# A change to a kernel

A Trainium2 kernel in raw Bass. Each change is traced through the code before it is run; then its result is given, and at the end why.

## The inputs

From the reference program:

~~~python
D_MODEL = 2048
BATCH = 1
SEQ = 256
DEPTH = 2
GRID_W = 64
CTX_LEN = 256
ROT_DIM = 64
ROPE_THETA = 10000.0
EPS = 1e-6
BLOCK_Q = 128
MLA_HEADS = 6
MLA_NOPE = 128
MLA_ROPE = ROT_DIM
MLA_V = 128
MLA_Q_RANK = 512
MLA_KV_RANK = 256
NA_HEADS = 5
NA_DIM = 128
WIN_H = 8
WIN_W = 16
DIFF_HEADS = 5
DIFF_QK = ROT_DIM
DIFF_V = 2 * DIFF_QK
MLA_W = MLA_HEADS * MLA_V
NA_W = NA_HEADS * NA_DIM
DIFF_W = DIFF_HEADS * DIFF_V
MIX = MLA_W + NA_W + DIFF_W
IN_SIZES = (MLA_Q_RANK, MLA_KV_RANK, MLA_ROPE,
            NA_W, NA_W, NA_W,
            DIFF_HEADS * 2 * DIFF_QK, DIFF_HEADS * 2 * DIFF_QK, DIFF_W,
            MIX)
IN_WIDTH = int(sum(IN_SIZES))
IN_SPLITS = tuple(int(s) for s in np.cumsum(IN_SIZES)[:-1])
kernel_name = 'hybrid_mla_natten_diff_dit'
_drawn_inputs = setup_inputs
def setup_inputs(seed: int = 0) -> dict:
    key = jax.random.key(seed)
    ks = jax.random.split(key, 20)
    def nrm(k, shape, s):
        return jax.random.normal(k, shape, jnp.float32) * s
    L, D = DEPTH, D_MODEL
    return {
        'x': nrm(ks[0], (BATCH, SEQ, D), 1.0),
        'c': nrm(ks[1], (BATCH, D), 1.0),
        'ctx': nrm(ks[2], (BATCH, CTX_LEN, D), 1.0),
        'c_ctx': nrm(ks[3], (D,), 1.0),
        'w_ada': nrm(ks[4], (L, D, 3 * D), 0.5 * D ** -0.5),
        'b_ada': nrm(ks[5], (L, 3 * D), 0.01),
        'norm_pre': 1.0 + nrm(ks[6], (L, D), 0.02),
        'norm_post': 1.0 + nrm(ks[7], (L, D), 0.02),
        'w_in': nrm(ks[8], (L, D, IN_WIDTH), D ** -0.5),
        'mla_q_norm': 1.0 + nrm(ks[9], (L, MLA_Q_RANK), 0.02),
        'mla_kv_norm': 1.0 + nrm(ks[10], (L, MLA_KV_RANK), 0.02),
        'w_uq': nrm(ks[11], (L, MLA_Q_RANK, MLA_HEADS * (MLA_NOPE + MLA_ROPE)), MLA_Q_RANK ** -0.5),
        'w_ukv': nrm(ks[12], (L, MLA_KV_RANK, MLA_HEADS * (MLA_NOPE + MLA_V)), MLA_KV_RANK ** -0.5),
        'na_rpb': nrm(ks[13], (L, NA_HEADS, 2 * WIN_H - 1, 2 * WIN_W - 1), 0.1),
        'diff_lq1': nrm(ks[14], (L, DIFF_QK), 0.1),
        'diff_lk1': nrm(ks[15], (L, DIFF_QK), 0.1),
        'diff_lq2': nrm(ks[16], (L, DIFF_QK), 0.1),
        'diff_lk2': nrm(ks[17], (L, DIFF_QK), 0.1),
        'diff_subln': 1.0 + nrm(ks[18], (L, DIFF_V), 0.02),
        'w_out': nrm(ks[19], (L, MIX, D), MIX ** -0.5),
    }
def setup_inputs(seed=0):
    import zlib
    import numpy as np
    out = dict(_drawn_inputs(seed))
    spreads = {}
    factors = {'norm_pre': 4.555,
     'norm_post': 6.424,
     'mla_q_norm': 8.0,
     'mla_kv_norm': 8.0,
     'na_rpb': 8.0,
     'diff_subln': 7.524}
    for name, (base, spread) in spreads.items():
        noise = np.random.default_rng([zlib.crc32(name.encode()), seed]).standard_normal(out[name].shape)
        drawn = base * np.exp(spread * noise) if base else spread * noise
        out[name] = __import__('jax').numpy.asarray(drawn.astype(out[name].dtype))
    for name, factor in factors.items():
        out[name] = (out[name] * factor).astype(out[name].dtype)
    return out
~~~

## The kernel

This version passes the check below. Parts that the changes do not touch are left out, as marked.

~~~python
import math
from contextlib import ExitStack
import numpy as np
import concourse.bass as bass
from concourse import mybir
F32 = mybir.dt.float32
F32R = mybir.dt.float32r
ALU = mybir.AluOpType
ACT = mybir.ActivationFunctionType
AX = mybir.AxisListType
P = 128
D = 2048
KT = D // P
CTX = 256
SEQ = 256
TOK = CTX + SEQ
LAT = slice(CTX, TOK)
LAYERS = 2
GRID_W = 64
ROT = 64
THETA = 10000.0
EPS = 1e-6
MLA_H, NA_H, DIFF_H = 6, 5, 5
HEADS = MLA_H + NA_H + DIFF_H
NOPE, ROPE = 128, 64
Q_RANK, KV_RANK = 512, 256
RPB_R, RPB_C = 15, 31
WIN_W = 16
NEG = -1.0e30
C_CQ = 0
C_CKV = Q_RANK
C_KR = C_CKV + KV_RANK
C_NA = C_KR + ROPE
C_DIFF = C_NA + 3 * NA_H * P
C_G = C_DIFF + 3 * DIFF_H * P
IN_W = C_G + HEADS * P
T_ID, T_REV, T_ROT, T_ONE = 0, 128, 256, 384
T_COS, T_SIN, T_MASK, T_SEL = 512, 768, 1024, 1088
T_W = 1090
V_C, V_PRE, V_POST, V_QN, V_KVN, V_SUB, V_N = 0, 32, 64, 96, 104, 108, 110
ADA_UNITS = 3 * D // 512
ADA_FIRST = 2 * D // 512
START_TILES = 4 * ADA_FIRST
LATE = LAYERS * ADA_UNITS - ADA_FIRST
HALVES = 8
PRE_TILES = 7
LAYER_TILES = PRE_TILES + 2 * MLA_H + 4 * NA_H + 4 * DIFF_H + KT
HEAD_TILES = 4
def tables():
# ... lines 50 to 65 left out
    t[:, T_COS:T_COS + SEQ] = np.tile(np.cos(ang), (2, 1))
    t[:, T_SIN:T_SIN + SEQ] = np.tile(np.sin(ang), (2, 1))
# ... lines 68 to 76 left out
    def __init__(self, first, i=0, per=4):
        self.n = first + per * i
        self.split = first % 2
        if first < START_TILES:
            self.raw, self.round = first % 4, first // 4 + (per // 4) * i
        else:
            self.raw, self.round = first % 2, START_TILES // 4 + (first - START_TILES) // 2 + (per // 2) * i
        self.first, self.i, self.per = first, i, per
    def ahead(self, k):
        return Tile(self.first + k, self.i, self.per)
# ... lines 87 to 101 left out
    def bank(self, key, name):
        return self.plan[key][4][name][0]
    def before(self, key, name, i=0):
        uses, _, step, _, at = self.plan[key]
        b, u, _ = at[name]
        return uses[b] + u + step[b] * i
    def filled(self, key, name, i=0):
        _, fills, _, step, at = self.plan[key]
        b, _, f = at[name]
        return fills[b] + f + 1 + step[b] * i
def head_groups(kind, L, j=0):
# ... lines 113 to 132 left out
def score_banks(kind, L):
    if kind == "diff":
        s = [("s_lat0a", 2), ("s_lat0b", 3), ("s_lat1a", 4), ("s_lat1b", 2)]
        return s + ([("s_ctxa", 3), ("s_ctxb", 4)] if L == 0 else [])
    s = [("s_lat0", 2), ("s_lat1", 3)]
    return s + ([("s_ctx", 4)] if L == 0 else [])
# ... lines 139 to 143 left out
    for L in range(LAYERS):
# ... lines 145 to 155 left out
def backbone(nc, table, x, c, ctx_in, c_ctx, w_ada, b_ada, norm_pre, norm_post, w_in, mla_q_norm, mla_kv_norm,
# ... lines 157 to 159 left out
    with stack:
        sem_names = []
        def sem(name):
            sem_names.append(name)
            return stack.enter_context(nc.semaphore(name))
        base = (nc.sbuf_base + 63) // 64 * 64
        KB = 1024
        def at(name, shape, off, dt=F32):
            return nc.alloc_sbuf_tensor_at(name, shape, dt, offset=base + off)
        Z = at("residual_mixed_out", [P, KT, TOK], 0)
# ... lines 170 to 208 left out
        tmp = at("tmp", [P, 4, TOK], off)
        lamr = at("lam_rows", [P, LAYERS * 4, DIFF_QK_], off)
        off += 8 * KB
        rs = at("rstd", [P, TOK], off)
        off += 2 * KB
        vcol = at("vec_cols", [P, V_N], off)
# ... lines 215 to 218 left out
        A = at("scale_cols", [P, LAYERS, KT, 2], off)
        off += 256
        G = at("gate_cols", [P, LAYERS, KT, 2], off)
# ... lines 222 to 249 left out
        ps = [stack.enter_context(nc.psum_tensor(f"bank{b}", [P, 512], F32)) for b in range(8)]
        spill = nc.dram_tensor("residual_spill", [P, KT, TOK], F32, kind="Internal").ap()
# ... lines 252 to 261 left out
        lam_loaded = sem("lam_loaded")
# ... lines 263 to 282 left out
        chi = sem("chi")
        hlo = sem("hlo")
        clo = sem("clo")
        cnorm = sem("cnorm")
# ... lines 287 to 307 left out
        def qcols(L):
            return slice(0, TOK) if L == 0 else LAT
        def act_halves(L):
            return (1, 0) if L == 0 else (1,)
        def mod_groups(L):
            return [(slice(0, TOK), (0, 1))] if L == 0 else [(LAT, (1,)), (slice(0, CTX), (0,))]
        mod0 = [0, KT]
        def row_groups(L):
            return (0, 1, 2) if L == 0 else (0, 1)
        def score_names(kind, L, r):
            nm = ("s_lat0", "s_lat1", "s_ctx")[r]
            return [nm + "a", nm + "b"] if kind == "diff" else [nm]
        def late_unit(kind, i=0):
            return {"pre": (0, 0, ADA_FIRST), "mla": (i + 1, 0, i + ADA_FIRST + 1), "na": (i + 4, 1, i),
                    "diff": (i + 9, 1, i + 5), "out": (i + 13, 1, i + 9)}[kind]
        block = stack.enter_context(nc.Block())
        @block.sync
        def _(sp):
            def load(t, src, dst):
                if t.first >= START_TILES + 2:
                    sp.wait_ge(lo_done, t.n - 1)
                elif t.first >= 4 or not isinstance(t.n, int):
                    sp.wait_ge(lo_done, t.n - 3)
                sp.dma_start(dst, src).then_inc(raw_loaded[t.raw], 16)
            def slot(t, c):
                return raw[:, t.raw, :].rearrange("p (k c) -> p k c", c=c)
            def w_cols(w, L, col):
                return w[L].rearrange("(k p) n -> p k n", p=P)[:, :, col]
            sp.dma_start(tab[:, :], table).then_inc(tab_loaded, 16)
            rows = [(V_C, c.rearrange("a (r p) -> (a r) p", p=P)), (V_C + 16, c_ctx.rearrange("(r p) -> r p", p=P)),
                    (V_PRE, norm_pre.rearrange("l (r p) -> (l r) p", p=P)),
                    (V_POST, norm_post.rearrange("l (r p) -> (l r) p", p=P)),
                    (V_QN, mla_q_norm.rearrange("l (r p) -> (l r) p", p=P)),
                    (V_KVN, mla_kv_norm.rearrange("l (r p) -> (l r) p", p=P)), (V_SUB, diff_subln)]
            sp.dma_start(brows[:, :], b_ada.rearrange("l (r p) -> (l r) p", p=P)).then_inc(vec_loaded, 16)
            for r0, src in rows:
                sp.dma_start(vrows[r0:r0 + src.shape[0], :], src).then_inc(vec_loaded, 16)
            sp.dma_start(xin[:, 0:2, :], ctx_in[0].rearrange("(b p) d -> p b d", p=P)).then_inc(x_loaded, 16)
            sp.dma_start(xin[:, 2:4, :], x[0].rearrange("(b p) d -> p b d", p=P)).then_inc(x_loaded, 16)
            for t in range(4):
                load(Tile(t), ada_src(w_ada, 0, t, 0), slot(Tile(t), 512))
            for L in range(LAYERS):
                for k, v in enumerate((diff_lq1, diff_lk1, diff_lq2, diff_lk2)):
                    src = bass.AP(v.tensor, L * DIFF_QK_, [[0, P], [1, DIFF_QK_]])
                    sp.dma_start(lamr[:, 4 * L + k, :], src).then_inc(lam_loaded, 16)
            for t in range(4):
                load(Tile(4 + t), ada_src(w_ada, 0, t, D), slot(Tile(4 + t), 512))
            with sp.Fori(1, ADA_FIRST // 2) as i:
                for j in range(2):
                    for t in range(4):
                        tl = Tile(4 * j + t, i, 8)
                        load(tl, ada_src(w_ada, 0, t, 512 * i + D * j), slot(tl, 512))
            for L in range(LAYERS):
                for t in range(PRE_TILES):
                    tl = Tile(first[L] + t)
                    load(tl, w_cols(w_in, L, slice(P * t, P * t + P)), slot(tl, P))
                with sp.Fori(0, MLA_H // 2) as i:
                    for j in range(2):
                        tl = Tile(mla0[L] + 2 * j, i)
                        sp.wait_ge(lo_done, tl.n - 1)
                        uq = w_uq[L].rearrange("(k p) n -> p k n", p=P)[:, :, bass.ds((2 * i + j) * (NOPE + ROPE), NOPE + ROPE)]
                        ukv = w_ukv[L].rearrange("(k p) n -> p k n", p=P)[:, :, bass.ds((2 * i + j) * 256, 256)]
                        sp.dma_start(raw[:, tl.raw, 768:1280].rearrange("p (k c) -> p k c", c=256), ukv).then_inc(ukv_loaded, 16)
                        sp.wait_ge(ukv_loaded, 16 * (L * MLA_H + j + 1) + 32 * i)
                        sp.dma_start(raw[:, tl.raw, 0:768].rearrange("p (k c) -> p k c", c=192), uq).then_inc(raw_loaded[tl.raw], 16)
                        tg = tl.ahead(1)
                        load(tg, w_cols(w_in, L, bass.ds(C_G + P * (2 * i + j), P)), slot(tg, P))
                with sp.Fori(0, NA_H) as i:
                    tl = Tile(na0[L], i)
                    for k, col in enumerate((C_NA, C_NA + NA_H * P, C_NA + 2 * NA_H * P, C_G + MLA_H * P)):
                        load(tl.ahead(k), w_cols(w_in, L, bass.ds(col + P * i, P)), slot(tl.ahead(k), P))
                    sp.wait_ge(tile_used, tl.n + 1)
                    for s in range(2):
                        src = bass.AP(na_rpb.tensor, L * NA_H * RPB_R * RPB_C + (5 - s) * RPB_C - 48 + i * (RPB_R * RPB_C),
                                      [[1, 64], [RPB_C, 6], [1, GRID_W]])
                        dst = bt[64 * s:64 * s + 64, :].rearrange("p (r c) -> p r c", c=GRID_W)
                        sp.dma_start(dst, src).then_inc(rpb_loaded, 16)
                with sp.Fori(0, DIFF_H) as i:
                    tl = Tile(diff0[L], i)
# ... lines 387 to 392 left out
            for g in range(8):
                q, blk = g // 2, g % 2
                sp.wait_ge(o_ready, g + 1)
                sp.dma_start(out[0, P * blk:P * blk + P, 512 * q:512 * q + 512],
                             oout[:, blk, 512 * q:512 * q + 512]).then_inc(stored, 16)
            sp.wait_ge(stored, 16 * 8)
        @block.gpsimd
        def _(pool):
            def load_half(unit, m):
                number, L, u = unit
                if not isinstance(number, int) or 8 * number + m >= 2:
                    pool.wait_ge(ada_added, 4 * (HALVES * number + m - 1))
                else:
                    pool.wait_ge(lo_done, START_TILES)
                src = w_ada[L].rearrange("(k p) n -> p k n", p=P)[:, 2 * m:2 * m + 2, bass.ds(512 * u, 512)]
                pool.dma_start(araw[:, m % 2, :].rearrange("p (k c) -> p k c", c=512), src).then_inc(half_loaded[m % 2], 16)
            pool.wait_ge(tab_loaded, 16)
            m = 0
            for L in range(LAYERS):
                for cols, _ in mod_groups(L):
                    for t in range(KT):
                        pool.wait_ge(hhi, m + 1)
                        nc.gpsimd.tensor_tensor(hl[:, t, cols], tmp[:, m % 4, cols], hh[:, t, cols].bitcast(F32),
                                                ALU.subtract).then_inc(hlo, 1)
                        m += 1
                if L == 0:
# ... lines 419 to 442 left out
        def _(act):
            def bank_of(key, name):
                b = banks.bank(key, name)
                return b, ps[b]
            def wait_filled(key, name, i=0):
                b = banks.bank(key, name)
                act.wait_ge(filled[b], banks.filled(key, name, i))
                return b
            def split_hi(t):
                act.wait_ge(raw_loaded[t.raw], 16 * (t.round + 1))
                if not isinstance(t.n, int) or t.n >= 2:
                    act.wait_ge(tile_used, t.n - 1)
                nc.scalar.activation(wh[:, t.split, :], raw[:, t.raw, :], ACT.Copy).then_inc(hi_done, 1)
            act.wait_ge(filled[0], banks.filled("vec", "vt"))
            nc.scalar.activation(tmp[:, 3, 0:32], ps[0][:, 0:32], ACT.Exp, scale=-1.0).then_inc(c_exp, 1)
            act.wait_ge(lam_dot, LAYERS)
            nc.scalar.activation(lexp, ldot, ACT.Exp).then_inc(lam_exp, 1)
            items = dict(xsq=0, ysq=0, root=0, mod=0, ylo=0, c=0, back=0, xnew=0)
            def squares(src, cols):
                k = items["xsq"]
                if k >= 3:
                    act.wait_ge(sq_used, k - 2)
                nc.scalar.activation(sqx[:, k % 3, cols], src, ACT.Square).then_inc(xsq_ready, 1)
                items["xsq"] = k + 1
            def take_root(cols):
                items["root"] += 1
                act.wait_ge(ms_ready, items["root"])
                nc.scalar.activation(rs[:, cols], rs[:, cols], ACT.Sqrt).then_inc(root_ready, 1)
            def modulated_hi(cols):
                for t in range(KT):
                    m = items["mod"]
                    act.wait_ge(hval, m + 1)
                    nc.scalar.activation(hh[:, t, cols], tmp[:, m % 4, cols], ACT.Copy).then_inc(hhi, 1)
                    items["mod"] = m + 1
            def new_squares(cols):
                for t in range(KT):
                    items["xnew"] += 1
                    act.wait_ge(xnew, items["xnew"])
                    squares(Z[:, t, cols], cols)
# ... lines 482 to 506 left out
            def ada_columns(number, key, name):
                act.wait_ge(ada_summed, number + 1)
                b, bank = bank_of(key, name)
                nc.scalar.activation(ada_flat[:, bass.ds(4 * number + 2 * KT, 4), :], bank[:, 0:8].rearrange("p (u s) -> p u s", s=2),
                                     ACT.Copy).then_inc(emptied[b], 1)
            def head(kind, L, i, j, tq, tg, H, D_no):
                key, s = (kind, L), str(j)
                Q = qcols(L)
                scale = {"mla": (NOPE + ROPE) ** -0.5, "na": P ** -0.5, "diff": ROT ** -0.5}[kind]
                def exps(r):
                    act.wait_ge(max_done[r], H + 1)
                    for m, name in enumerate(score_names(kind, L, r)):
                        b, bank = bank_of(key, name + s)
                        if r < 2:
                            nc.scalar.activation(probs[:, m, r, :], bank[:, :], ACT.Exp, bias=nmx[:, m, r, 0:1],
                                                 accum_out=sm[:, m, r, 0:1]).then_inc(emptied[b], 1)
                        else:
                            for t in range(2):
                                e = nc.scalar.activation(probs[:, m, r, 256 * t:256 * t + 256], bank[:, 256 * t:256 * t + 256],
                                                         ACT.Exp, bias=nmx[:, m, r, t:t + 1], accum_out=sm[:, m, r, t:t + 1])
                            e.then_inc(emptied[b], 1)
                if kind == "mla":
                    b = wait_filled(key, "qn" + s, i)
                    nc.scalar.activation(qk[:, 0, Q], ps[b][:, Q], ACT.Copy, scale=scale).then_inc(emptied[b], 1)
                    b = wait_filled(key, "qr" + s, i)
                    nc.scalar.activation(qr[0:64, Q], ps[b][0:64, Q], ACT.Copy, scale=scale).then_inc(emptied[b], 1)
                    b = wait_filled(key, "kn" + s, i)
                    nc.scalar.activation(qk[:, 1, :], ps[b][:, :], ACT.Copy).then_inc(emptied[b], 1)
                    act.wait_ge(tile_used, tq.n + 1)
                    b, bank = bank_of(key, "v" + s)
                    nc.scalar.activation(vT[:, :], bank[:, :], ACT.Copy).then_inc(emptied[b], 1)
                    if L == 0 and j == 0:
                        ada_columns(late_unit(kind, i)[0] - 1, key, "ac0")
# ... lines 540 to 542 left out
                else:
                    act.wait_ge(tile_used, tq.n + 1)
                    b, bank = bank_of(key, "q" + s)
                    nc.scalar.activation(qk[:, 0, Q], bank[:, Q], ACT.Copy, scale=scale).then_inc(emptied[b], 1)
                    split_hi(tq.ahead(2))
                    if L == 0:
                        ada_columns(late_unit(kind, i)[0] - 1, key, "ac0")
                    act.wait_ge(tile_used, tq.ahead(1).n + 1)
                    b, bank = bank_of(key, "k" + s)
                    nc.scalar.activation(qk[:, 1, :], bank[:, :], ACT.Copy).then_inc(emptied[b], 1)
                    split_hi(tq.ahead(3))
                    for r in row_groups(L):
                        exps(r)
                    act.wait_ge(tile_used, tq.ahead(2).n + 1)
                    b, bank = bank_of(key, "v" + s)
                    nc.scalar.activation(vT[:, :], bank[:, :], ACT.Copy).then_inc(emptied[b], 1)
                    split_hi(tq.ahead(4))
                for r in row_groups(L):
# ... lines 561 to 563 left out
                    else:
                        dst, src = ptc[:, :, :], ps[b][:, :].rearrange("p (k q) -> p k q", q=CTX)
                    nc.scalar.activation(dst, src, ACT.Copy).then_inc(emptied[b], 1)
                if kind == "diff":
                    b = wait_filled(key, "o" + s, i)
                    nc.scalar.activation(sq[1][:, Q], ps[b][:, Q], ACT.Square).then_inc(dsq_ready, 1)
                    act.wait_ge(emptied[6], banks.before(key, "ss" + s, i) + 1)
                    nc.scalar.activation(rs[:, Q], rs[:, Q], ACT.Sqrt).then_inc(droot_ready, 1)
                split_hi(tg.ahead(2))
                b7 = "rot" + s if kind != "na" else "o" + s
# ... lines 574 to 578 left out
            for L in range(LAYERS):
                key = ("pre", L)
                Q = qcols(L)
                def pre_tile(t):
                    tl = Tile(first[L] + t)
                    act.wait_ge(tile_used, tl.n + 1)
                    b, bank = bank_of(key, f"t{t}")
                    if t < 6:
                        cols = Q if t < 4 else slice(0, TOK)
                        dst = cqraw[:, t, cols] if t < 4 else kvraw[:, t - 4, cols]
                        squares(bank[:, cols], cols)
                        nc.scalar.activation(dst, bank[:, cols], ACT.Copy).then_inc(emptied[b], 1)
                    else:
                        nc.scalar.activation(kr[:, :], bank[:, :], ACT.Copy).then_inc(emptied[b], 1)
                    split_hi(tl.ahead(2))
                if L == 0:
# ... lines 595 to 597 left out
                else:
                    pre_tile(0)
                    take_root(slice(0, CTX))
                    new_squares(slice(0, CTX))
                    pre_tile(1)
                    take_root(slice(0, CTX))
                    modulated_hi(slice(0, CTX))
                for t in range(2, PRE_TILES):
                    pre_tile(t)
                    if t not in (4, 5):
                        continue
                    nt, dsth = (4, cqh) if t == 4 else (2, kvh)
                    cols = Q if nt == 4 else slice(0, TOK)
                    take_root(cols)
                    act.wait_ge(spilled, 16 * (L + 1))
                    for u in range(nt):
                        items["c"] += 1
                        act.wait_ge(cnorm, items["c"])
                        nc.scalar.activation(dsth[:, u, cols], tmp[:, u % 2, cols], ACT.Copy).then_inc(chi, 1)
                with act.Fori(0, MLA_H // 2) as i:
                    for j in range(2):
                        tq = Tile(mla0[L] + 2 * j, i)
                        head("mla", L, i, j, tq, tq.ahead(1), HEADS * L + j + 2 * i, None)
                with act.Fori(0, NA_H) as i:
                    tq = Tile(na0[L], i)
                    head("na", L, i, 0, tq, tq.ahead(3), HEADS * L + MLA_H + i, None)
                with act.Fori(0, DIFF_H) as i:
                    tq = Tile(diff0[L], i)
                    head("diff", L, i, 0, tq, tq.ahead(3), HEADS * L + MLA_H + NA_H + i, DIFF_H * L + i)
                act.wait_ge(filled[7], banks.filled(("diff", L), "o0", DIFF_H - 1))
                act.dma_start(xback[:, :, :], spill[:, :, LAT]).then_inc(back, 16)
                act.wait_ge(tile_used, out0[L])
                for t in range(KT):
                    if t == KT - 2:
                        act.wait_ge(emptied[7], banks.before(("diff", L), "o0", DIFF_H - 2) + 1)
                    if t == KT - 1:
                        act.wait_ge(emptied[7], banks.before(("diff", L), "o0", DIFF_H - 1) + 1)
                    nc.scalar.activation(hh[:, t, Q], Z[:, t, Q], ACT.Copy).then_inc(yhi, 1)
                act.wait_ge(consts_ready, 2 + L)
                def out_tile(i, k, ahead):
# ... lines 638 to 670 left out
            for g in range(8):
                q, blk = g // 2, g % 2
                b = wait_filled("final", f"o{g}")
                nc.scalar.activation(oout[:, blk, 512 * q:512 * q + 512], ps[b][:, :], ACT.Copy).then_inc(o_ready, 1)
        @block.vector
        def _(dve):
            links = [0]
            step = dict(i=0, per=0, k=0)
            def link(ins):
                step["k"] += 1
                ins.then_inc(dve_chain, 1)
                dve.wait_ge(dve_chain, links[0] + step["k"] + step["per"] * step["i"])
            def begin(i=0, per=0):
                step.update(i=i, per=per, k=0)
            def end(trips=1):
                if step["per"]:
                    assert step["k"] == step["per"], ("links of a step", step["k"])
                links[0] += step["k"] * trips
            def bank_of(key, name):
                b = banks.bank(key, name)
                return b, ps[b]
            def wait_filled(key, name, i=0):
                b = banks.bank(key, name)
                dve.wait_ge(filled[b], banks.filled(key, name, i))
                return b
            def wait_emptied(key, name, i=0):
                b = banks.bank(key, name)
                dve.wait_ge(emptied[b], banks.before(key, name, i) + 1)
            def split_lo(t):
                dve.wait_ge(hi_done, t.n + 1)
                nc.vector.tensor_tensor(wl[:, t.split, :], raw[:, t.raw, :], wh[:, t.split, :].bitcast(F32),
                                        ALU.subtract).then_inc(lo_done, 1)
            begin()
            link(nc.vector.memset(cst[:, :].bitcast(F32), 0.0))
# ... lines 705 to 709 left out
            nc.vector.tensor_copy(bcol[:, :], ps[b][:, P:P + LAYERS * 3 * KT])
            nc.vector.tensor_copy(vcol[:, :], ps[b][:, 0:V_N]).then_inc(emptied[b], 1)
            csv = cst[:, 0:4 * KT].rearrange("p (k e) -> p k e", e=4)
            for s in range(2):
# ... lines 714 to 716 left out
            last.then_inc(c_ready, 1)
            dve.wait_ge(lam_loaded, 16 * 4 * LAYERS)
            for L in range(LAYERS):
                for t in range(2):
# ... lines 721 to 729 left out
            n = dict(root=0, mod=0, c=0, ysq=0, xsq=KT)
            def rstd(src, width, cols, emptied_bank=None, uses=0):
                nc.vector.tensor_scalar(rs[:, cols], src, 1.0 / width, EPS, ALU.mult, ALU.add).then_inc(ms_ready, 1)
                n["root"] += 1
                dve.wait_ge(root_ready, n["root"])
                if emptied_bank is None:
                    link(nc.vector.reciprocal(rs[:, cols], rs[:, cols]))
                else:
                    nc.vector.reciprocal(rs[:, cols], rs[:, cols]).then_inc(emptied[emptied_bank], 1)
                    dve.wait_ge(emptied[emptied_bank], uses)
            def rstd_of(key, name, width, cols):
                b = banks.bank(key, name)
                rstd(ps[b][:, cols], width, cols, b, banks.before(key, name) + 1)
            def ada_step(i):
                for j in range(2):
                    for t in range(4):
                        split_lo(Tile(4 * j + t, i, 8).ahead(2))
                    b = wait_filled("ada", f"col{j}", i)
                    nc.vector.tensor_copy(ada[:, 0, bass.ds(4 * i + KT * j, 4), :],
                                          ps[b][:, 0:8].rearrange("p (u s) -> p u s", s=2)).then_inc(emptied[b], 1)
# ... lines 750 to 758 left out
            def add_bias(L, c0, c1):
                link(nc.vector.tensor_tensor(ada[:, L, c0:c1, :], ada[:, L, c0:c1, :],
                                             bcol[:, 3 * KT * L + c0:3 * KT * L + c1, None].to_broadcast([P, c1 - c0, 2]), ALU.add))
            def scale_columns(L):
                pre = vcol[:, V_PRE + KT * L:V_PRE + KT * L + KT]
                for s in range(2):
                    last = nc.vector.scalar_tensor_tensor(out=A[:, L, :, s], in0=ada[:, L, KT:2 * KT, s], scalar=1.0, in1=pre,
                                                          op0=ALU.add, op1=ALU.mult)
                return last
            def gate_columns(L):
                post = vcol[:, V_POST + KT * L:V_POST + KT * L + KT]
                for s in range(2):
                    last = nc.vector.tensor_tensor(G[:, L, :, s], ada[:, L, 2 * KT:3 * KT, s], post, ALU.mult)
                return last
# ... lines 773 to 783 left out
            def add_halves(unit, h0, h1):
                number = unit[0]
                for h in range(h0, h1):
                    dve.wait_ge(half_loaded[h % 2], 16 * (4 * number + h // 2 + 1))
                    for kk in range(2):
                        k = 2 * h + kk
                        w = araw[:, h % 2, 512 * kk:512 * kk + 512]
                        for s in range(2):
                            c_k = scol[:, KT * s + k:KT * s + k + 1]
                            if k == 0:
                                if s == 0 and not (isinstance(number, int) and number == 0):
                                    dve.wait_ge(ada_summed, number)
                                nc.vector.tensor_scalar(aacc[:, s, :], w, c_k, None, ALU.mult).then_inc(ada_added, 1)
                            else:
                                dve.wait_ge(ada_added, 32 * number + 2 * k + s - 1)
                                nc.vector.scalar_tensor_tensor(out=aacc[:, s, :], in0=w, scalar=c_k, in1=aacc[:, s, :],
                                                               op0=ALU.mult, op1=ALU.add).then_inc(ada_added, 1)
            def modulate(L, cols, halves):
                for t in range(KT):
                    m = n["mod"]
                    v = tmp[:, m % 4, :]
                    if m >= 4:
                        dve.wait_ge(hlo, m - 3)
                    link(nc.vector.tensor_tensor(v[:, cols], Z[:, t, cols], rs[:, cols], ALU.mult))
                    for a in halves:
                        e = stream[a]
                        last = nc.vector.tensor_scalar(v[:, half[a]], v[:, half[a]], A[:, L, t, e:e + 1], ada[:, L, t, e:e + 1],
                                                       ALU.mult, ALU.add)
                    last.then_inc(hval, 1)
                    n["mod"] = m + 1
            def new_residual(cols, part):
                dve.wait_ge(back, 16 * part)
                for t in range(KT):
                    link(nc.vector.tensor_tensor(Z[:, t, cols], Z[:, t, cols], rs[:, cols], ALU.mult))
                    nc.vector.tensor_tensor(Z[:, t, cols], Z[:, t, cols], xback[:, t, :], ALU.add).then_inc(xnew, 1)
            def rope(key, name, i, bufs, rows):
                b = wait_filled(key, name, i)
                nb = bufs.shape[1]
                src = ps[b][rows, 0:256 * nb].rearrange("p (a t) -> p a t", a=nb)
                t = tmp[rows, 0, 0:256 * nb].rearrange("p (a t) -> p a t", a=nb)
                cs, sn = (v[rows, None, :].to_broadcast([src.shape[0], nb, SEQ]) for v in (cos, sin))
                nc.vector.tensor_tensor(t, src, sn, ALU.mult).then_inc(emptied[b], 1)
                link(nc.vector.tensor_tensor(bufs, bufs, cs, ALU.mult))
                dve.wait_ge(emptied[b], banks.before(key, name, i) + 1)
                nc.vector.tensor_tensor(bufs, bufs, t, ALU.add).then_inc(roped, 1)
            def head(kind, L, i, j, tq, tg, H, y_at, D_no):
                key, s = (kind, L), str(j)
                Q = qcols(L)
                steps = SPREAD[kind][j]
                def late_ada(a):
                    if L == 0:
                        h0 = sum(sum(v) for v in SPREAD[kind][:j]) + sum(steps[:a])
                        add_halves(late_unit(kind, i), h0, h0 + steps[a])
                def values():
                    b = wait_filled(key, "vn" + s, i)
                    nc.vector.tensor_copy(vN[:, :, :], ps[b][:, :].rearrange("p (k d) -> p k d", d=P)).then_inc(emptied[b], 1)
                def maxima(r):
                    for m, name in enumerate(score_names(kind, L, r)):
                        b = wait_filled(key, name + s, i)
                        if r < 2:
                            last = nc.vector.tensor_reduce(nmx[:, m, r, 0:1], ps[b][:, :], AX.X, ALU.max, negate=True)
                        else:
                            last = nc.vector.tensor_reduce(nmx[:, m, r, :], ps[b][:, :].rearrange("p (q k) -> p q k", q=2),
                                                           AX.X, ALU.max, negate=True)
                    last.then_inc(max_done[r], 1)
# ... lines 849 to 887 left out
                if kind == "diff":
                    b = wait_filled(key, "ss" + s, i)
                    nc.vector.tensor_scalar(rs[:, Q], ps[b][:, Q], 1.0 / P, EPS, ALU.mult, ALU.add).then_inc(emptied[b], 1)
                late_ada(3)
                split_lo(tg.ahead(2))
# ... lines 893 to 900 left out
                if kind == "diff":
                    b, bank = bank_of(key, "o" + s)
                    nc.vector.scalar_tensor_tensor(out=y, in0=bank[:, Q], scalar=subc[:, L:L + 1], in1=gs[:, Q],
                                                   op0=ALU.mult, op1=ALU.mult).then_inc(emptied[b], 1)
                else:
                    b = wait_filled(key, "o" + s, i)
                    nc.vector.tensor_tensor(y, ps[b][:, Q], gs[:, Q], ALU.mult).then_inc(emptied[b], 1)
            for L in range(LAYERS):
                key = ("pre", L)
                Q = qcols(L)
                begin()
                def ahead(t):
                    split_lo(Tile(first[L] + t + 2))
                def compressed(name, nt, raws, dsth, dstl, v0):
                    cols = Q if name == "ssq" else slice(0, TOK)
                    n["xsq"] += nt
                    dve.wait_ge(sq_used, n["xsq"])
                    rstd_of(key, name, P * nt, cols)
                    for t in range(nt):
                        nc.vector.scalar_tensor_tensor(out=tmp[:, t % 2, cols], in0=raws[:, t, cols], scalar=vcol[:, v0 + t:v0 + t + 1],
                                                       in1=rs[:, cols], op0=ALU.mult, op1=ALU.mult).then_inc(cnorm, 1)
                        n["c"] += 1
                        dve.wait_ge(chi, n["c"])
                        nc.vector.tensor_tensor(dstl[:, t, cols], tmp[:, t % 2, cols], dsth[:, t, cols].bitcast(F32), ALU.subtract).then_inc(clo, 1)
                if L == 0:
                    modulate(0, slice(0, TOK), (0, 1))
                    ahead(0)
                    ahead(1)
                else:
                    ahead(0)
                    rstd_of(("post", 0), "ssy", D, slice(0, CTX))
                    new_residual(slice(0, CTX), 2)
                    ahead(1)
                    n["xsq"] += KT + 1
                    dve.wait_ge(sq_used, n["xsq"])
                    n["xsq"] -= 1
                    rstd_of(key, "ssx1", D, slice(0, CTX))
                    modulate(1, slice(0, CTX), (0,))
                for t in range(2, PRE_TILES):
                    ahead(t)
                    if L == 0 and t < 2 + HALVES // 2:
                        add_halves(late_unit("pre"), 2 * (t - 2), 2 * (t - 1))
                    if t == 4:
                        compressed("ssq", 4, cqraw, cqh, cql, V_QN + 4 * L)
                    elif t == 5:
                        compressed("sskv", 2, kvraw, kvh, kvl, V_KVN + 2 * L)
                rope(key, "rot", 0, kr[0:64, None, LAT], slice(0, 64))
                dve.wait_ge(roped, ropes * L + 1)
                end()
                i_links = LINKS[("mla", L)]
                with dve.Fori(0, MLA_H // 2) as i:
                    begin(i, i_links)
                    for j in range(2):
                        tq = Tile(mla0[L] + 2 * j, i)
                        head("mla", L, i, j, tq, tq.ahead(1), HEADS * L + j + 2 * i, bass.ds(2 * i + j, 1), None)
                end(MLA_H // 2)
                with dve.Fori(0, NA_H) as i:
                    begin(i, LINKS[("na", L)])
                    tq = Tile(na0[L], i)
                    head("na", L, i, 0, tq, tq.ahead(3), HEADS * L + MLA_H + i, bass.ds(MLA_H + i, 1), None)
                end(NA_H)
                if L == 0:
                    begin()
                    dve.wait_ge(emptied[5], banks.before(("na", 0), "ac0", 0) + 1)
                    add_bias(0, 2 * KT, 3 * KT)
                    gate_columns(0).then_inc(consts_ready, 1)
                    end()
# ... lines 968 to 972 left out
                for t in range(KT):
                    dve.wait_ge(yhi, L * KT + t + 1)
                    nc.vector.tensor_tensor(hl[:, t, Q], Z[:, t, Q], hh[:, t, Q].bitcast(F32), ALU.subtract).then_inc(ylo, 1)
                def out_tile(i, k, ahead):
                    dve.wait_ge(ysq_ready, n["ysq"] + 4 * i + k + 1)
                    if isinstance(i, int) and i == 0 and k == 0:
                        nc.vector.tensor_copy(acc[:, Q], sq[0][:, Q]).then_inc(acc_ready, 1)
                    else:
                        dve.wait_ge(acc_ready, n["ysq"] + 4 * i + k)
                        nc.vector.tensor_tensor(acc[:, Q], acc[:, Q], sq[k % 2][:, Q], ALU.add).then_inc(acc_ready, 1)
                    if ahead:
                        split_lo(Tile(out0[L] + k, i).ahead(2))
# ... lines 985 to 1017 left out
        def _(pe):
            def claim(key, name, i=0):
                b = banks.bank(key, name)
                u = banks.before(key, name, i)
                if not isinstance(u, int) or u > 0:
                    pe.wait_ge(emptied[b], u)
                return b, ps[b]
            def wait_emptied(key, name, i=0):
                b = banks.bank(key, name)
                pe.wait_ge(emptied[b], banks.before(key, name, i) + 1)
            def mm3(out_ap, w, slot_, c0, cols_w, xh, xl, k, tok, start, stop):
                a, b = wh[:, slot_, c0:c0 + cols_w], wl[:, slot_, c0:c0 + cols_w]
                nc.tensor.matmul(out_ap, a, xh[:, k, tok], start=start, stop=False)
                nc.tensor.matmul(out_ap, a, xl[:, k, tok], start=False, stop=False)
                return nc.tensor.matmul(out_ap, b, xh[:, k, tok], start=False, stop=stop)
            def project(bank, t, tok, k0=0, k1=KT):
                for k in range(k0, k1):
                    last = mm3(bank[:, tok], None, t.split, P * k, P, hh, hl, k, tok, k == 0, k == KT - 1)
                return last
# ... lines 1037 to 1042 left out
            def add_squares(bank, cols, first_one, last_one):
                k = items["xsq"]
                pe.wait_ge(xsq_ready, k + 1)
                nc.tensor.matmul(bank[:, cols], ones, sqx[:, k % 3, cols], start=first_one, stop=last_one).then_inc(sq_used, 1)
                items["xsq"] = k + 1
            def turn_tokens(d):
                b, bank = claim("x", f"x{d}")
                for blk in range(4):
                    last = nc.tensor.transpose(bank[:, P * blk:P * blk + P], xin[:, blk, P * d:P * d + P], ident)
                last.then_inc(filled[b], 1)
# ... lines 1053 to 1074 left out
            def add_token_squares(d0):
                for d in (d0, d0 + 1):
                    add_squares(ps[banks.bank("sumx", "ssx0")], slice(0, TOK), d == 0, d == KT - 1)
# ... lines 1078 to 1083 left out
            def sum_unit(number, key, name, i=0):
                pe.wait_ge(ada_added, 32 * number + 32)
                _, bank = claim(key, name, i)
                for u in range(4):
                    for s in range(2):
                        last = nc.tensor.matmul(bank[:, 2 * u + s:2 * u + s + 1], aacc[:, s, P * u:P * u + P], ones[:, 0:1],
                                                start=True, stop=True)
                last.then_inc(ada_summed, 1)
            def head(kind, L, i, j, tq, tg, H, NA_no, rope_no, D_no):
                key, s = (kind, L), str(j)
                Q = qcols(L)
# ... lines 1095 to 1120 left out
                def gate(k0, k1):
                    if k0 == 0:
                        pe.wait_ge(lo_done, tg.n + 1)
                        claim(key, "g" + s, i)
                    last = project(ps[banks.bank(key, "g" + s)], tg, Q, k0, k1)
                    if k1 == KT:
                        last.then_inc(tile_used, 1)
                def turn_values():
                    wait_emptied(key, "v" + s, i)
                    b, bank = claim(key, "vn" + s, i)
                    for kt in range(4):
                        last = nc.tensor.transpose(bank[:, P * kt:P * kt + P], vT[:, P * kt:P * kt + P], ident)
                    last.then_inc(filled[b], 1)
# ... lines 1134 to 1182 left out
                else:
                    project(vbank, tv, allt, 14 if kind == "diff" else 12, KT).then_inc(tile_used, 1)
                    gate(0, 4)
                    turn_values()
# ... lines 1187 to 1221 left out
            for L in range(LAYERS):
                key = ("pre", L)
                Q = qcols(L)
                allt = slice(0, TOK)
                def pre_tile(t):
                    tl = Tile(first[L] + t)
                    pe.wait_ge(lo_done, tl.n + 1)
                    b, bank = claim(key, f"t{t}")
                    tok = Q if t < 4 else allt
                    if t == 0 or (L == 1 and t == 4):
                        for k in range(KT):
                            pe.wait_ge(hlo, (KT * L if t == 0 else 2 * KT) + k + 1)
                            last = project(bank, tl, tok, k, k + 1)
                    elif L == 1 and t == 1:
                        _, sbank = claim(key, "ssx1")
                        for k in range(KT):
                            last = project(bank, tl, tok, k, k + 1)
                            if k == KT - 1:
                                last.then_inc(tile_used, 1)
                            if k == 0:
                                sums(0)
                            add_squares(sbank, slice(0, CTX), k == 0, k == KT - 1)
                    elif t == PRE_TILES - 1:
                        project(bank, tl, tok, 0, 4)
                        sums(t - 1)
                        last = project(bank, tl, tok, 4, KT)
                    else:
                        last = project(bank, tl, tok)
                    if not (L == 1 and t == 1):
                        last.then_inc(tile_used, 1)
                        if 0 < t < PRE_TILES - 1:
                            sums(t - 1)
                def sums(t):
                    if t < 6:
                        name = "ssq" if t < 4 else "sskv"
                        if t in (0, 4):
                            claim(key, name)
                        add_squares(ps[banks.bank(key, name)], Q if t < 4 else allt, t in (0, 4), t in (3, 5))
                if L == 1:
                    b, bank = claim(key, "ssx0")
                    for k in range(KT):
                        add_squares(bank, LAT, k == 0, k == KT - 1)
                for t in range(PRE_TILES):
                    pre_tile(t)
                wait_emptied(key, "t6")
                b, bank = claim(key, "rot")
                nc.tensor.matmul(bank[:, 0:256], rotm[0:64, :], kr[0:64, LAT], start=True, stop=True).then_inc(filled[b], 1)
                pe.wait_ge(clo, 6 * L + 4)
                with pe.Fori(0, MLA_H // 2) as i:
                    for j in range(2):
# ... lines 1272 to 1279 left out
                def out_tile(i, k):
                    tl = Tile(out0[L] + k, i)
                    pe.wait_ge(lo_done, tl.n + 1)
                    b, bank = claim(("out", L), f"y{k}", i)
                    if isinstance(i, int) and k == 0:
                        for kk in range(KT):
                            pe.wait_ge(ylo, L * KT + kk + 1)
                            last = project(bank, tl, Q, kk, kk + 1)
                    else:
                        last = project(bank, tl, Q)
                    last.then_inc(tile_used, 1)
# ... lines 1291 to 1304 left out
            for g in range(8):
                q, blk = g // 2, g % 2
                b, bank = claim("final", f"o{g}")
                pe.wait_ge(xnew, 2 * KT * (LAYERS - 1) + 4 * q + 4)
                for dd in range(4):
                    t0 = CTX + P * blk
                    last = nc.tensor.transpose(bank[:, P * dd:P * dd + P], Z[:, 4 * q + dd, t0:t0 + P], ident)
                last.then_inc(filled[b], 1)
DIFF_QK_ = ROT
SPREAD = {"mla": ((2, 0, 0, 2), (2, 0, 0, 2)), "na": ((4, 0, 0, 4),), "diff": ((4, 0, 2, 2),)}
LINKS = {("mla", 0): 14, ("mla", 1): 12, ("na", 0): 6, ("na", 1): 5, ("diff", 0): 14, ("diff", 1): 11}
def ada_src(w_ada, L, quarter, col):
    v = w_ada[L].rearrange("(k p) n -> p k n", p=P)
    return v[:, 4 * quarter:4 * quarter + 4, bass.ds(col, 512)] if not isinstance(col, int) else v[:, 4 * quarter:4 * quarter + 4, col:col + 512]
_INS = ["x", "c", "ctx", "c_ctx", "w_ada", "b_ada", "norm_pre", "norm_post", "w_in", "mla_q_norm", "mla_kv_norm",
        "w_uq", "w_ukv", "na_rpb", "diff_lq1", "diff_lk1", "diff_lq2", "diff_lk2", "diff_subln", "w_out"]
_OUTS = [((1, SEQ, D), "float32")]
def kernel(**inputs):
# ... lines 1323 to 1328 left out
    args = [nc.dram_tensor("in_table_dram", (P, T_W), _mybir.dt.float32, kind="ExternalInput").ap()]
    for name in _INS:
        a = _np.ascontiguousarray(inputs[name])
        arrays[f"in_{name}_dram"] = a
        args.append(nc.dram_tensor(f"in_{name}_dram", a.shape, _mybir.dt.from_np(a.dtype), kind="ExternalInput").ap())
    for i, (shape, dtype) in enumerate(_OUTS):
        dt = _mybir.dt.from_np(_np.dtype(dtype))
        args.append(nc.dram_tensor(f"out_{i}_dram", shape, dt, kind="ExternalOutput").ap())
# ... lines 1337 to 1341 left out
~~~

## The check

Each version is built for the chip and then run in the instruction-level simulator with its race detector on. The run must end, and the outputs must be finite and agree with the reference within bounds. A version can fail by a data race, a semaphore race, a deadlock, NaN or inf, wrong values, a read of memory that it has not written, or a refusal by the build. The simulator fills memory that was never written with NaN and refuses most reads of bytes that still belong to an earlier tile.

## Change 1, to the kernel above

~~~diff
--- before.py
+++ after.py
@@ -342,14 +342,14 @@
             sp.dma_start(brows[:, :], b_ada.rearrange("l (r p) -> (l r) p", p=P)).then_inc(vec_loaded, 16)
             for r0, src in rows:
                 sp.dma_start(vrows[r0:r0 + src.shape[0], :], src).then_inc(vec_loaded, 16)
+            for L in range(LAYERS):
+                for k, v in enumerate((diff_lq1, diff_lk1, diff_lq2, diff_lk2)):
+                    src = bass.AP(v.tensor, L * DIFF_QK_, [[0, P], [1, DIFF_QK_]])
+                    sp.dma_start(lamr[:, 4 * L + k, :], src).then_inc(lam_loaded, 16)
             sp.dma_start(xin[:, 0:2, :], ctx_in[0].rearrange("(b p) d -> p b d", p=P)).then_inc(x_loaded, 16)
             sp.dma_start(xin[:, 2:4, :], x[0].rearrange("(b p) d -> p b d", p=P)).then_inc(x_loaded, 16)
             for t in range(4):
                 load(Tile(t), ada_src(w_ada, 0, t, 0), slot(Tile(t), 512))
-            for L in range(LAYERS):
-                for k, v in enumerate((diff_lq1, diff_lk1, diff_lq2, diff_lk2)):
-                    src = bass.AP(v.tensor, L * DIFF_QK_, [[0, P], [1, DIFF_QK_]])
-                    sp.dma_start(lamr[:, 4 * L + k, :], src).then_inc(lam_loaded, 16)
             for t in range(4):
                 load(Tile(4 + t), ada_src(w_ada, 0, t, D), slot(Tile(4 + t), 512))
             with sp.Fori(1, ADA_FIRST // 2) as i:
@@ -613,7 +613,7 @@
                     for u in range(nt):
                         items["c"] += 1
                         act.wait_ge(cnorm, items["c"])
-                        nc.scalar.activation(dsth[:, u, cols], tmp[:, u % 2, cols], ACT.Copy).then_inc(chi, 1)
+                        nc.scalar.activation(dsth[:, u, cols], tmp[:, u, cols], ACT.Copy).then_inc(chi, 1)
                 with act.Fori(0, MLA_H // 2) as i:
                     for j in range(2):
                         tq = Tile(mla0[L] + 2 * j, i)
@@ -916,12 +916,16 @@
                     n["xsq"] += nt
                     dve.wait_ge(sq_used, n["xsq"])
                     rstd_of(key, name, P * nt, cols)
-                    for t in range(nt):
-                        nc.vector.scalar_tensor_tensor(out=tmp[:, t % 2, cols], in0=raws[:, t, cols], scalar=vcol[:, v0 + t:v0 + t + 1],
-                                                       in1=rs[:, cols], op0=ALU.mult, op1=ALU.mult).then_inc(cnorm, 1)
-                        n["c"] += 1
-                        dve.wait_ge(chi, n["c"])
-                        nc.vector.tensor_tensor(dstl[:, t, cols], tmp[:, t % 2, cols], dsth[:, t, cols].bitcast(F32), ALU.subtract).then_inc(clo, 1)
+                    for t in range(nt + 1):
+                        if t < nt:
+                            nc.vector.scalar_tensor_tensor(out=tmp[:, t, cols], in0=raws[:, t, cols], scalar=vcol[:, v0 + t:v0 + t + 1],
+                                                           in1=rs[:, cols], op0=ALU.mult, op1=ALU.mult).then_inc(cnorm, 1)
+                        if t:
+                            n["c"] += 1
+                            dve.wait_ge(chi, n["c"])
+                            nc.vector.tensor_tensor(dstl[:, t - 1, cols], tmp[:, t - 1, cols], dsth[:, t - 1, cols].bitcast(F32),
+                                                    ALU.subtract).then_inc(clo, 1)
+                    dve.wait_ge(clo, n["c"])
                 if L == 0:
                     modulate(0, slice(0, TOK), (0, 1))
                     ahead(0)
@@ -938,14 +942,16 @@
                     modulate(1, slice(0, CTX), (0,))
                 for t in range(2, PRE_TILES):
                     ahead(t)
-                    if L == 0 and t < 2 + HALVES // 2:
-                        add_halves(late_unit("pre"), 2 * (t - 2), 2 * (t - 1))
+                    if L == 0 and t < 4:
+                        add_halves(late_unit("pre"), 3 * (t - 2), 3 * (t - 1))
                     if t == 4:
                         compressed("ssq", 4, cqraw, cqh, cql, V_QN + 4 * L)
                     elif t == 5:
                         compressed("sskv", 2, kvraw, kvh, kvl, V_KVN + 2 * L)
                 rope(key, "rot", 0, kr[0:64, None, LAT], slice(0, 64))
                 dve.wait_ge(roped, ropes * L + 1)
+                if L == 0:
+                    add_halves(late_unit("pre"), 6, HALVES)
                 end()
                 i_links = LINKS[("mla", L)]
                 with dve.Fori(0, MLA_H // 2) as i:
@@ -1242,9 +1248,9 @@
                                 sums(0)
                             add_squares(sbank, slice(0, CTX), k == 0, k == KT - 1)
                     elif t == PRE_TILES - 1:
-                        project(bank, tl, tok, 0, 4)
+                        project(bank, tl, tok, 0, 10)
                         sums(t - 1)
-                        last = project(bank, tl, tok, 4, KT)
+                        last = project(bank, tl, tok, 10, KT)
                     else:
                         last = project(bank, tl, tok)
                     if not (L == 1 and t == 1):
~~~

### Trace

1. The hunks, in order.
 - SP: the eight `lamr` DMAs (`lam_loaded`) move ahead of the two `xin` DMAs and `Tile(0..3)`.
 - ACT: the `chi` copy reads `tmp[:, u, cols]` instead of `tmp[:, u % 2, cols]`.
 - DVE `compressed`: skewed loop of `nt + 1` trips, `tmp[:, t]` slots, and a closing `dve.wait_ge(clo, n["c"])`.
 - DVE `pre`: for L = 0 the halves go 3 + 3 at t = 2, 3, and 2 after `roped`. Touched: `araw`, `aacc`, `half_loaded`, `ada_added`.
 - PE: tile 6 splits at k = 10 instead of 4 around `sums(5)`.

2. The `lamr` move. `tmp` and `lamr` share one `off`. `lamr` is 8*64*4 = 2048 bytes, exactly `tmp[:, 0, :]`. Can an earlier issue meet another writer of those bytes? In the old order the statements between were two `xin` DMAs and `load(Tile(t))` for t = 0..3. For these, `t.first >= 4` is false and `t.n` is an int, so `load` waits for nothing. The old DMAs were therefore equally unordered against the other engines. The early ACT write `tmp[:, 3, 0:32]` lies in slot 3, outside `lamr`.

3. The consumer waits `lam_loaded >= 16*4*LAYERS` = 128, the full total of eight DMAs. An intermediate count is never used, so completion in any order is harmless. The `load(Tile(4 + t))` calls and their `lo_done` waits keep their place.

4. The slots of `tmp`. For nt = 4 slots 0..3 are written; the old code wrote only 0 and 1. `tmp` has four slots, so the index is in bounds. For nt = 2, slots 0 and 1. ACT uses u = 0..nt-1, the same mapping.

5. Question: may slots 2 and 3 still be read by Pool from `modulate`? In L = 0, m runs 0..15. The last DVE wait in `modulate` is `hlo >= 12` at m = 15, so reads of m = 12..15 are open there, slots 2 and 3 among them. `compressed("ssq")` first waits `sq_used >= n["xsq"]` = 16 + 4 = 20. On PE the twentieth square is `sums(3)`, issued in `pre_tile(4)`, after `pre_tile(0)` waited `hlo` up to 16. Thus all Pool reads are finished before DVE writes slot 2. The ACT reads of the same slots precede Pool through `hhi`.

6. Same question in L = 1. The CTX group is m = 32..47, giving `hlo` 33..48. PE tile 4 waits `2 * KT + k + 1`, up to 48, then issues `sums(3)`. The printed PE order in this layer is 16 for `ssx0`, 1 for `sums(0)`, 16 for `ssx1`, then t1, t2, t3: 36 squares. DVE adds KT + 1 - 1 + 4 = 20 to its base in the printed lines, so its base must have grown by 16 for the LAT squares in the omitted lines; 20 + 16 = 36 agrees. The count therefore names `sums(3)`, behind `hlo >= 48`. The full-width kv pass comes later still.

7. The skewed loop, nt = 4, L = 0. Trip 0: write slot 0, `cnorm` 1. Trip 1: write slot 1, `cnorm` 2; n["c"] = 1, wait `chi` 1, subtract slot 0, `clo` 1. Trip 2: `cnorm` 3, wait `chi` 2, subtract slot 1. Trip 4: no write, wait `chi` 4, subtract slot 3, `clo` 4. Then `clo >= 4`. ACT does wait `cnorm` c, copy, `chi` c for c = 1..4. Neither side waits for something behind its own wait. The same-engine read-after-write on `tmp[t-1]` is covered through `cnorm`, ACT and `chi`; the Trainium skill says the VectorE drain alone would not cover it.

8. Counts later: kv makes n["c"] 6 and `clo` 6; layer 1 makes 10 and 12. PE's `clo >= 6 * L + 4` still names the fourth ssq item, since `clo` rises in the same item order. The kv write of slot 0 follows `clo >= 4`, and ACT's reads of it ended at `chi` 4. Could `rs` be overwritten by kv's `rstd` while the scaling reads it? Those multiplications were followed by `chi` 4, which needs `cnorm` 4. Could a destination alias harm the skew? Writing `dstl[:, t-1]` now follows the multiply of item t, later than before; ACT's write of `dsth[:, t-1]` may overlap the read of `raws[:, t]`. `dsth` is written only after `spilled`, which points at storage freed by the residual, while `raws` is filled by ACT during the same phase before that wait on tiles 0..3; `raws` must already survive `dsth[:, 0]` being written before item 1 was read in the old order. The same holds for every t, so the aliasing requirement is unchanged.

9. `rope` writes `tmp[rows, 0]` after `clo >= 6`, so every reader of slot 0 is finished.

10. The halves. t = 2 takes h = 0, 1, 2; t = 3 takes 3, 4, 5; later 6, 7. Coverage is 0..7 once each. Waits on `half_loaded[h % 2]`: h = 0 needs 16, h = 2 needs 32 on slot 0, h = 5 needs 48 on slot 1, h = 6 and 7 need 64. Pool's `load_half` for m = 2 waits `ada_added >= 4`, given by h = 0 before DVE asks for h = 2. For m = 6 it waits 20 and for m = 7 it waits 24; DVE has posted 24 after h = 5. So all loads of this unit proceed with DVE still in tiles 4 to 6.

11. Could Pool owe someone work that now waits for 28 or 32? Before the ssq pass the old code also stood at 24, so `spilled >= 16`, needed by ACT at t = 4, meets the same Pool state. At t = 5 the same `spilled` value has already been reached. PE's `sum_unit` waits `ada_added >= 32`; ACT reads unit 0 as `late_unit("mla", 0)[0] - 1` = 0 under the mla key `ac0`, past PE's `rot` claim. DVE's last halves need only Pool loads already allowed, so no cycle forms.

12. The `aacc` chain. At h = 6, k = 12, s = 0 the wait is 2*12 - 1 = 23, the increment by k = 11, s = 0, the last write of that half of `aacc`; for s = 1 it is 24. The next unit starts with k = 0 and `ada_summed >= 1`. No `link` occurs in `add_halves`, so `end()` adds the same total and `LINKS` for the heads still match.

13. PE tile 6. k runs 0..9, then `sums(5)`, then 10..15. `project` starts at k == 0 and stops at KT - 1, so the group stays whole. The square goes to the `sskv` bank while `t6` stays open, as with the split at 4. `sums(5)` needs `xsq_ready` from ACT's `pre_tile(5)`, which needs tile 5's `tile_used`, already posted. No dependence on tile 6's own completion exists.

14. Nothing found fails. The omitted memory map and Pool body remain a small uncertainty. The riskiest new access is DVE's write to `tmp` slots 2 and 3; `dve.wait_ge(sq_used, n["xsq"])`, behind PE's `hlo` waits, closes it. The forecast is a pass.

Verdict before the run: it passes the check (chance of passing: 92 in 100).

### Result

The version passed the check.

## Why change 1 passed

A near version failed with a data race:

~~~text
RaceCondition: Single-core race (core 0)
WRITE(tmp_81) without proper synchronization with prior op READ(tmp_81) which is DVE instruction #164, but this WRITE is only synchronized with DVE instructions through #163.
Prior Instruction I-3038 : DVE TensorTensor wait:S[chi]>=5 out=[dt.float32r@ckv_lo_74_set:[[1024, 128], [1, 512]]] in=[dt.float32@tmp_81_set:[[2048, 128], [1, 512]], dt.float32@ckv_hi_61_set:[[1024, 128], [1, 512]]] op=AluOpType.subtract  update:S[clo]++1
[cut]
~~~

From that version to this one:

~~~diff
--- before.py
+++ after.py
@@ -926,4 +926,5 @@
                             nc.vector.tensor_tensor(dstl[:, t - 1, cols], tmp[:, t - 1, cols], dsth[:, t - 1, cols].bitcast(F32),
                                                     ALU.subtract).then_inc(clo, 1)
+                    dve.wait_ge(clo, n["c"])
                 if L == 0:
                     modulate(0, slice(0, TOK), (0, 1))
~~~

The risky place is the end of `compressed`. The skew issues the second kv multiply before the subtract that reads slot 0 of `tmp`.

In the near version the kv order on DVE is multiply 0, multiply 1, subtract 0, subtract 1. The last wait, `chi` 6, follows ACT's copy of item 1, which follows `cnorm` from multiply 1. It says nothing of subtract 0. The next printed write of slot 0 is `rope`'s `nc.vector.tensor_tensor(t, src, sn, ALU.mult)`, whose wait on the `rot` bank is filled by PE without waiting for kv's `clo`.

The message fits: the unordered read is the subtract with `wait:S[chi]>=5` into `ckv_lo`, DVE #164, while the write is ordered only through #163, likely multiply 1. The writing instruction is cut, so `rope` is the likely partner.

`dve.wait_ge(clo, n["c"])` waits for 6 there and orders both subtracts before `rope`. In the passing kernel before the change, subtract 0 preceded multiply 1 on the queue, so `cnorm`, ACT and `chi` covered it. The deciding rule comes from the message: a write must be ordered after the earlier read even on one engine. The Trainium skill's VectorE page states only the same-engine read-after-write case. A race on a chip was not run.

The trace in hindsight. The forecast was right. Step 9 decided it: "`rope` writes `tmp[rows, 0]` after `clo >= 6`". It names the wait whose removal races, though it does not show that `chi` 6 alone leaves the kv slot 0 subtract uncovered. Step 6 inferred 16 LAT squares from left-out lines, and step 8 guessed at the storage behind `spilled`. The pass shows that neither led to a fault in the simulator, and that the left-out memory map and Pool body, which step 14 doubted, held none; it does not itself confirm the count or the storage.

To carry over. When a produce, wait, subtract loop is skewed so that the next multiply precedes the last subtract, check which semaphore now orders each scratch read before the next writer of that slot, also on the same engine. A handshake raised by the later multiply does not cover a subtract issued after it.
